# A change to a kernel

A Trainium2 kernel in Tile. Each change is traced through the code before it is run; then its result is given, and at the end why.

## The inputs

From the reference program:

~~~python
D_MODEL = 1024
BATCH = 1
SEQ = 128
DEPTH = 2
DEC_BATCH = 1
DEC_SEQ = 512
PAST_LEN = 128
GRID_W = 64
N_EVEN = (DEPTH + 1) // 2
N_ODD = DEPTH // 2
N_MOD = 9
D_FF = 2816
EPS = 1e-6
CONV_CH = D_MODEL // 2
CONV_W = 31
HG_HEADS = 4
HG_KDIM = 128
HG_VDIM = 128
HG_WIDTH = HG_HEADS * HG_KDIM
HG_CHUNK = 64
EVEN_IN = 2 * CONV_CH + 5 * HG_WIDTH
EVEN_MIX = CONV_CH + HG_HEADS * HG_VDIM
N_HEADS = 16
N_KV_HEADS = 4
HEAD_DIM = 64
GROUP = N_HEADS // N_KV_HEADS
WINDOW = 128
BLOCK = 128
ODD_IN = (N_HEADS + 2 * N_KV_HEADS) * HEAD_DIM
ROPE_AX = HEAD_DIM // 2
ROPE_BASE = 10000.0
kernel_name = 'hybrid_diffusion_conv_hgrn2_swa_step'
F32 = jnp.float32
_drawn_inputs = setup_inputs
def setup_inputs(seed: int = 0) -> dict:
    key = jax.random.key(seed)
    ks = jax.random.split(key, 26)
    nrm = lambda k, shape, s: jax.random.normal(k, shape, F32) * s
    return {
        'x_prompt': nrm(ks[0], (BATCH, SEQ, D_MODEL), 1.0),
        'x_sample': nrm(ks[1], (DEC_BATCH, DEC_SEQ, D_MODEL), 1.0),
        'c': nrm(ks[2], (DEC_BATCH, D_MODEL), 1.0),
        'state_hgrn': nrm(ks[3], (DEC_BATCH, N_EVEN, 2, HG_HEADS, HG_KDIM, HG_VDIM), 0.5),
        'cache_k': nrm(ks[4], (DEC_BATCH, N_ODD, PAST_LEN, N_KV_HEADS, HEAD_DIM), 1.0),
        'cache_v': nrm(ks[5], (DEC_BATCH, N_ODD, PAST_LEN, N_KV_HEADS, HEAD_DIM), 1.0),
        'c_ctx': nrm(ks[6], (D_MODEL,), 1.0),
        'w_mod': nrm(ks[7], (DEPTH, D_MODEL, N_MOD * D_MODEL), 0.5 * D_MODEL ** -0.5),
        'b_mod': nrm(ks[8], (DEPTH, N_MOD * D_MODEL), 0.02),
        'norm_g': 1.0 + nrm(ks[9], (DEPTH, 3, D_MODEL), 0.05),
        'ffn_w_in': nrm(ks[10], (DEPTH, 2, D_MODEL, 2 * D_FF), D_MODEL ** -0.5),
        'ffn_w_out': nrm(ks[11], (DEPTH, 2, D_FF, D_MODEL), D_FF ** -0.5),
        'ev_w_in': nrm(ks[12], (N_EVEN, D_MODEL, EVEN_IN), D_MODEL ** -0.5),
        'ev_w_out': nrm(ks[13], (N_EVEN, EVEN_MIX, D_MODEL), EVEN_MIX ** -0.5),
        'conv_w': nrm(ks[14], (N_EVEN, CONV_W, CONV_CH), CONV_W ** -0.5),
        'conv_b': nrm(ks[15], (N_EVEN, CONV_CH), 0.02),
        'conv_ln_g': 1.0 + nrm(ks[16], (N_EVEN, CONV_CH), 0.05),
        'conv_ln_b': nrm(ks[17], (N_EVEN, CONV_CH), 0.02),
        'hg_lb_raw': nrm(ks[18], (2, DEPTH + 1, HG_WIDTH), 0.5),
        'hg_norm_g': 1.0 + nrm(ks[19], (N_EVEN, HG_VDIM), 0.05),
        'od_w_in': nrm(ks[20], (N_ODD, D_MODEL, ODD_IN), D_MODEL ** -0.5),
        'od_w_out': nrm(ks[21], (N_ODD, N_HEADS * HEAD_DIM, D_MODEL), (N_HEADS * HEAD_DIM) ** -0.5),
        'q_norm_g': 1.0 + nrm(ks[22], (N_ODD, HEAD_DIM), 0.05),
        'k_norm_g': 1.0 + nrm(ks[23], (N_ODD, HEAD_DIM), 0.05),
        'sinks': nrm(ks[24], (N_ODD, N_HEADS), 0.5),
    }
def setup_inputs(seed=0):
    import zlib
    import numpy as np
    out = dict(_drawn_inputs(seed))
    spreads = {}
    factors = {'state_hgrn': 8.0,
     'cache_k': 4.079,
     'cache_v': 3.157,
     'conv_b': 8.0,
     'conv_ln_g': 6.819,
     'conv_ln_b': 8.0,
     'hg_norm_g': 7.774,
     'q_norm_g': 8.0,
     'sinks': 64.0}
    for name, (base, spread) in spreads.items():
        noise = np.random.default_rng([zlib.crc32(name.encode()), seed]).standard_normal(out[name].shape)
        drawn = base * np.exp(spread * noise) if base else spread * noise
        out[name] = __import__('jax').numpy.asarray(drawn.astype(out[name].dtype))
    for name, factor in factors.items():
        out[name] = (out[name] * factor).astype(out[name].dtype)
    return out
~~~

## The kernel

This version passes the check below. Parts that the changes do not touch are left out, as marked.

~~~python
import collections
from contextlib import ExitStack
import concourse.bass as bass
import concourse.tile as tile
from concourse import mybir
from concourse._compat import with_exitstack
F32 = mybir.dt.float32
F32R = mybir.dt.float32r
I32 = mybir.dt.int32
U8 = mybir.dt.uint8
AF = mybir.ActivationFunctionType
ALU = mybir.AluOpType
AX = mybir.AxisListType
P = 128
D = 1024
KD = D // P
TP, TS = 128, 512
T = TP + TS
# ... lines 19 to 25 stand in the diff
CONV_W = 31
N_PAIRS, N_SLOTS, N_WIDE = 16, 18, 6
WIDE = T + 45
AHEAD = 400
# ... lines 30 to 36 stand in the diff
ODD_START = (1, 1, 0, 0)
LAG, GROUPS = 1, (1, 2, 1)
STEP, NORM_STEP = 2800, 3500
SPLIT_AHEAD = 100
EPS = 1e-6
EVEN_ORDER = "b0 a0 a1 q0 s0 c1 g0 q1 d0 s1 c2 g1 c3 n0 q2 d1 s2 v1 g2 q3 d2 s3 g3 x0 e0 m06 d3 m68".split()
NEG = -1.0e30
R_COND, R_BMOD, R_NG, R_CB, R_CG, R_CLB, R_LB, R_HG, R_QK, R_CW = 0, 16, 160, 208, 212, 216, 220, 244, 245, 247
N_ROWS = 371
def segments(c0, n):
    out = []
    if c0 < TP:
        out.append((c0, min(TP, c0 + n) - c0, 0))
    s = max(c0, TP)
# ... lines 51 to 56 stand in the diff
class Trunk:
    def __init__(self, ctx, tc, i, o):
        self.tc, self.nc, self.i, self.o = tc, tc.nc, i, o
# ... lines 60 to 67 stand in the diff
        self.held = {}
        self.tmp = pool("tmp", 3)
        self.small = pool("small", 2)
        self.psum = ctx.enter_context(tc.tile_pool(name="psum", bufs=1, space=bass.MemoryType.PSUM))
        self.fillers, self.points = [], []
# ... lines 73 to 78 stand in the diff
        j = self.free_pairs.pop(0)
        self.held[name] = ("pair", j)
        return self.slots.tile([P, 2, T], dtype, tag=f"pair{j}", name=name)
    def two(self, name, dtype):
        if self.free_pairs:
            t = self.pair(name, dtype)
            return t[:, 0], t[:, 1]
        self.held[name] = ("two", None)
        return self.slot(f"{name}hi", dtype), self.slot(f"{name}lo", dtype)
    def slot(self, name, dtype=F32, n=T):
        assert name not in self.held, name
        if n > T:
            j = next(j for j in self.free_slots if j < N_WIDE)
            self.free_slots.remove(j)
            self.held[name] = ("slot", j)
            return self.slots.tile([P, WIDE], dtype, tag=f"slot{j}", name=name)[:, :n]
        never = float("inf")
        halves = [x for x in self.halves if x[2] == dtype]
        age = {"half": self.freed["half", halves[0][0], halves[0][1]] if halves else never,
               "slot": self.freed["slot", self.free_slots[0]] if self.free_slots else never,
               "pair": self.freed["pair", self.free_pairs[0]] if self.free_pairs else never}
        order = ("slot", "half", "pair")
        if self.spread_out:
            order = sorted(order, key=age.get) if dtype == F32 else ("slot", "half", "pair")
            if dtype == F32 and len(self.free_slots) <= KEPT:
                order = sorted(("half", "pair"), key=age.get) + ["slot"]
        kind = next(k for k in order if age[k] < never)
        if kind == "slot":
            j = next((j for j in self.free_slots if j >= N_WIDE and not self.spread_out), self.free_slots[0])
            self.free_slots.remove(j)
            self.held[name] = ("slot", j)
            return self.slots.tile([P, WIDE if j < N_WIDE else T], dtype, tag=f"slot{j}", name=name)[:, :n]
        if kind == "half":
            half = halves[0]
            self.halves.remove(half)
        else:
            j = self.free_pairs.pop(0)
            t = self.slots.tile([P, 2, T], dtype, tag=f"pair{j}", name=name)
            half = (j, 0, dtype, t)
            self.halves.append((j, 1, dtype, t))
            self.freed["half", j, 1] = self.freed["pair", j]
        self.held[name] = ("half", half)
        return half[3][:, half[1], :n]
    def free(self, *names):
        for name in names:
            kind, j = self.held.pop(name)
            if kind == "two":
                self.free(f"{name}hi", f"{name}lo")
                continue
            if kind == "all":
                self.free(*j)
                continue
            self.clock += 1
            if kind == "half":
                self.halves.append(j)
                self.freed["half", j[0], j[1]] = self.clock
                kind, j = "pair", j[0]
                both = [x for x in self.halves if x[0] == j]
                if len(both) < 2:
                    continue
                self.halves = [x for x in self.halves if x[0] != j]
            self.freed[kind, j] = self.clock
            (self.free_slots if kind == "slot" else self.free_pairs).append(j)
    def banks(self, n_mm, n_acc=0, n_mod=0):
        n_aux = 8 - n_mm - n_acc - n_mod
        self.bank, b = {}, 0
        for kind, n in (("mod", n_mod), ("mm", n_mm), ("acc", n_acc), ("aux", n_aux)):
            self.bank[kind] = list(range(b, b + n))
            b += n
    def ps(self, kind, name):
        ring = self.bank[kind]
        ring.append(ring.pop(0))
        return self.psum.tile([P, 512], F32, tag=f"bank{ring[-1]}", name=name)
    def mm(self, name):
        return self.ps("mm", name)
    def aux(self, name):
        return self.ps("aux", name)
    def fill(self, n=1):
# ... lines 157 to 165 stand in the diff
    def constants(self):
        nc, c, i = self.nc, self.const, self.i
        self.ident = c.tile([P, P], F32, name="ident")
        nc.sync.dma_start(out=self.ident, in_=i["ident"])
        self.one = c.tile([P, 1], F32, name="one")
        nc.gpsimd.memset(self.one, 1.0)
        self.zero = c.tile([P, 1], F32, name="zero")
        nc.gpsimd.memset(self.zero, 0.0)
        self.eps = c.tile([P, 1], F32, name="eps")
        nc.gpsimd.memset(self.eps, EPS)
        self.eps5 = c.tile([P, 1], F32, name="eps5")
        nc.gpsimd.memset(self.eps5, 1e-5)
        self.ones_d = c.tile([P, 1], F32, name="ones_d")
        nc.gpsimd.memset(self.ones_d, 1.0 / D)
# ... lines 180 to 190 left out
        self.modv = [c.tile([P, 9, KD, 2], F32, name=f"modv{l}") for l in range(2)]
        self.modA = c.tile([P, 6, KD, 2], F32, name="modA")
# ... lines 193 to 198 left out
        ps = self.aux(f"vps{b}")
        nc.tensor.transpose(ps[:, 0:n], vr[0:n, :], self.ident[0:n, 0:n])
        nc.scalar.copy(out=self.vecs[:, b * P:b * P + n], in_=ps[:, 0:n])
        self.free(f"vr{b}")
    def load_x(self):
        nc, i = self.nc, self.i
        self.xt = self.xp.tile([P, KD, T], F32, name="x")
        self.X = [self.xt[:, k, :] for k in range(KD)]
        rows = []
        for b in range(NB):
            src = i["x_prompt"][0] if b == 0 else i["x_sample"][0, (b - 1) * P:b * P, :]
# ... lines 210 to 216 left out
    def transpose_x(self, rows):
        nc = self.nc
        sums = self.small.tile([P, 16], F32, tag="rs", name="xsum", bufs=4)
        for b in range(NB):
            for h in range(2):
                sq = self.tmp.tile([P, 512], F32, tag="tmp", name="xsq")
                nc.scalar.activation(out=sq, in_=rows[b][h], func=AF.Square,
                                     accum_out=sums[:, h * NB + b:h * NB + b + 1])
                ps = self.mm(f"xps{b}_{h}")
                for j in range(4):
                    nc.tensor.transpose(ps[:, j * P:(j + 1) * P], rows[b][h][:, j * P:(j + 1) * P], self.ident)
                nc.vector.tensor_copy(self.xt[:, h * 4:h * 4 + 4, b * P:(b + 1) * P],
                                      ps.rearrange("p (j t) -> p j t", t=P))
                self.free(f"xr{b}_{h}")
        r = self.small.tile([P, 16], F32, tag="rs", name="r_x", bufs=4)
        r = r[:, 0:NB]
        nc.vector.tensor_tensor(out=r, in0=sums[:, 0:NB], in1=sums[:, NB:2 * NB], op=ALU.add)
# ... lines 234 to 243 stand in the diff
        self.cond32 = self.slot("cond32", n=KD * 32).rearrange("p (k c) -> p k c", c=32)
        nc.gpsimd.memset(self.cond32, 0.0)
        nc.gpsimd.memset(self.pick, 0.0)
        nc.gpsimd.memset(self.pick[:, 1:2], 1.0)
        for c in range(2):
            for out in (self.cond32, self.cond):
                nc.scalar.activation(out=out[:, :, c], in_=self.vecs[:, R_COND + c * KD:R_COND + (c + 1) * KD],
                                     func=AF.Silu)
    def mod_piece(self, l, slot, q):
        nc = self.nc
        ps = self.aux(f"mps{l}_{slot}_{q}")
        for kh in range(2):
            raw = self.load_w(self.i["w_mod"][l, kh * 512:(kh + 1) * 512, slot * D + q * 256:slot * D + (q + 1) * 256],
                              f"wm{l}_{slot}_{q}_{kh}")
            for j in range(4):
                nc.tensor.matmul(ps[32 * j:32 * j + 32, 0:256], lhsT=self.cond32[:, kh * 4 + j, :], rhs=raw[:, j, :],
                                 start=(kh == 0), stop=(kh == 1), tile_position=(0, 32 * j), skip_group_check=True)
        sb = self.tmp.tile([P, 512], F32, tag="tmp", name=f"msb{l}_{slot}_{q}")[:, 0:256]
        nc.scalar.copy(out=sb, in_=ps[:, 0:256])
        for t in range(2):
            nc.tensor.transpose(ps[:, 256 + t * P:256 + (t + 1) * P], sb[:, t * P:(t + 1) * P], self.ident)
        ks = slice(2 * q, 2 * q + 2)
        nc.vector.tensor_reduce(out=self.modv[l][:, slot, ks, :],
                                in_=ps[:, 256:512].rearrange("p (t j c) -> p t c j", j=4, c=32)[:, :, 0:2, :],
                                axis=AX.X, op=ALU.add)
        self.mod_use(l, slot, ks)
    def mod_step(self, l, slot, k):
# ... lines 271 to 274 left out
        for c in range(2):
            for j in range(2):
                acc, part = self.mod_acc[l, slot][c][j], w[:, 0, j * 512:(j + 1) * 512]
                col = self.cond[:, k, c:c + 1]
# ... lines 279 to 282 left out
    def mod_sum(self, l, slot):
        nc = self.nc
        ps = self.ps("mod", f"mps{l}_{slot}")
        acc = self.mod_acc.pop((l, slot))
# ... lines 287 to 292 left out
        sb = self.tmp.tile([P, 512], F32, tag="tmp", name=f"msb{l}_{slot}")[:, 0:256]
        nc.scalar.copy(out=sb, in_=ps[:, 0:256])
        for t in range(2):
            nc.tensor.transpose(ps[:, 256 + t * P:256 + (t + 1) * P], sb[:, t * P:(t + 1) * P], self.ident)
        src = ps[:, 256:512].rearrange("p (t j c) -> p j t c", j=4, c=32)[:, :, :, 0:2]
        nc.vector.tensor_copy(self.modv[l][:, slot].rearrange("p (j t) c -> p j t c", t=2), src)
        self.mod_use(l, slot, slice(0, KD))
    def mod_use(self, l, slot, ks):
        nc = self.nc
        m = self.modv[l][:, slot, ks, :]
        nk = ks.stop - ks.start
        wide = lambda r: (self.vecs[:, r + ks.start:r + ks.stop].rearrange("p (k o) -> p k o", o=1)
                          .to_broadcast([P, nk, 2]))
        nc.vector.tensor_tensor(out=m, in0=m, in1=wide(R_BMOD + l * 72 + slot * KD), op=ALU.add)
        i, kind = divmod(slot, 3)
        n = l * 3 + i
        if kind == 1:
            nc.vector.scalar_tensor_tensor(out=self.modA[:, n, ks], in0=m, scalar=1.0, in1=wide(R_NG + n * KD),
                                           op0=ALU.add, op1=ALU.mult)
        if kind == 2:
            nc.vector.tensor_scalar(out=self.modG[:, n, ks], in0=m, scalar1=(1.0 if i == 1 else 0.5), scalar2=None,
# ... lines 314 to 322 stand in the diff
            nc.scalar.activation(out=self.acc[:, c0:c0 + n], in_=self.X[0][:, c0:c0 + n], func=AF.Square)
            return
        if k >= KD - self.apart:
            if c == 0:
                self.accs.append(self.slot(f"apart{k}"))
            a = self.accs[k - KD + self.apart]
            nc.scalar.activation(out=a[:, c0:c0 + n], in_=self.X[k][:, c0:c0 + n], func=AF.Square)
            return
        sq = self.tmp.tile([P, 512], F32, tag="tmp", name="sq")
        nc.scalar.activation(out=sq[:, 0:n], in_=self.X[k][:, c0:c0 + n], func=AF.Square)
        nc.gpsimd.tensor_tensor(out=self.acc[:, c0:c0 + n], in0=self.acc[:, c0:c0 + n], in1=sq[:, 0:n], op=ALU.add)
    def rstd(self, sq_tiles, blocks, scale_col, eps, name, eng=None):
        nc = self.nc
        ps = self.aux(f"rs_{name}")
        m = len(blocks)
        for j, t0 in enumerate(blocks):
            for a, (s, s0) in enumerate(sq_tiles):
                nc.tensor.matmul(ps[:, j:j + 1], lhsT=s[:, t0 - s0:t0 - s0 + P], rhs=scale_col,
                                 start=(a == 0), stop=(a == len(sq_tiles) - 1), skip_group_check=True)
        r = self.small.tile([P, 16], F32, tag="rs", name=f"r_{name}", bufs=4)
        if eng:
            nc.scalar.activation(out=r[:, 0:m], in_=ps[:, 0:m], func=AF.Identity, bias=eps)
            self.inv_root(r[:, 0:m], r[:, 0:m], 1.0, name, eng)
        else:
            nc.scalar.activation(out=r[:, 0:m], in_=ps[:, 0:m], func=AF.Sqrt, bias=eps)
            nc.vector.reciprocal(out=r[:, 0:m], in_=r[:, 0:m])
        return r
    def inv_root(self, r, x, scale, name, eng=None):
# ... lines 351 to 354 left out
        tt = lambda out, a, b: eng.tensor_tensor(out=out, in0=a, in1=b, op=ALU.mult)
        nc.vector.tensor_scalar(out=y.bitcast(I32), in0=x.bitcast(I32), scalar1=-0.5, scalar2=float(0x5F1FFFF9),
                                op0=ALU.mult, op1=ALU.add)
        def add_times(out, a, c, b):
            if eng is nc.vector:
                eng.scalar_tensor_tensor(out=out, in0=a, scalar=c, in1=b, op0=ALU.add, op1=ALU.mult)
            else:
                eng.tensor_scalar(out=a, in0=a, scalar1=c, scalar2=None, op0=ALU.add)
# ... lines 363 to 365 left out
        eng.tensor_scalar(out=t, in0=t, scalar1=-0.703952253, scalar2=0.703952253 * 2.38924456,
                          op0=ALU.mult, op1=ALU.add)
        tt(y, t, y)
        tt(t, y, y)
        tt(t, t, x)
# ... lines 371 to 385 stand in the diff
    def norm_apply(self, n, c, pb, ks):
        nc = self.nc
        c0, w = CHUNKS[c]
        shift = self.modv[n // 3][:, 3 * (n % 3)]
        for k in ks:
            if c == 0:
                self.hhi[k], self.hlo[k] = self.two(f"h{k}", F32R)
            t = self.tmp.tile([P, 512], F32, tag="tmp", name="nt")
            for s0, sn, g in segments(c0, w):
                a = slice(s0 - c0, s0 - c0 + sn)
                b = slice(s0, s0 + sn)
                nc.vector.scalar_tensor_tensor(out=t[:, a], in0=self.X[k][:, b], scalar=self.modA[:, n, k, g:g + 1],
                                               in1=pb[:, a], op0=ALU.mult, op1=ALU.mult)
                nc.scalar.activation(out=self.hhi[k][:, b], in_=t[:, a], func=AF.Identity,
                                     bias=shift[:, k, g:g + 1])
# ... lines 401 to 407 stand in the diff
        nk, w = ap.shape[0] // P, ap.shape[1]
        with self.tc.high_priority(offset=AHEAD):
            raw = self.rawp.tile([P, KD * P], F32, tag="raw", name=f"raw_{name}")[:, 0:nk * w]
            raw = raw.rearrange("p (k m) -> p k m", m=w)
            self.nc.sync.dma_start(out=raw, in_=ap.rearrange("(k p) m -> p k m", p=P))
        return raw
    def split_w(self, raw, name):
# ... lines 415 to 421 stand in the diff
    def split_w_slots(self, raw, name):
        nk = raw.shape[1]
        view = lambda a: a.rearrange("p (k m) -> p k m", m=P)
        parts, names = ([], []), []
        with self.tc.high_priority(offset=AHEAD):
            def slot():
                names.append(f"{name}_{len(names)}")
                return view(self.slot(names[-1], F32R))
            a = min(nk, 5)
# ... lines 431 to 434 left out
            rest = nk - a
# ... lines 436 to 444 left out
        self.held[name] = ("all", names)
        return parts
    def split_x(self, src, hi, lo):
        nc = self.nc
        nc.scalar.copy(out=hi, in_=src)
        nc.vector.tensor_tensor(out=lo, in0=src, in1=hi.bitcast(F32), op=ALU.subtract)
    def product(self, *args):
        run(self.product_steps(*args))
    def product_steps(self, ps, w, x, c0, n):
        nc = self.nc
        (whi, wlo), (xhi, xlo) = w, x
        nk = len(xhi)
        for k in range(nk):
            terms = ((whi, xhi), (whi, xlo), (wlo, xhi))
            for j, (a, b) in enumerate(terms):
                self.last_mm = nc.tensor.matmul(ps, lhsT=a[k], rhs=b[k][:, c0:c0 + n],
                                                start=(k == 0 and j == 0), stop=(k == nk - 1 and j == 2))
            yield
    def ffn_first(self, l, which, j):
        w = self.i["ffn_w_in"][l, which]
        return [(w[:, o + j * P:o + (j + 1) * P], f"w{nm}{l}{which}_{j}") for nm, o in (("g", 0), ("u", DFF))]
    def prefetch(self):
        for ap, name in self.upcoming:
            self.ready[name] = self.split_w_slots(self.load_w(ap, name), name)
        self.upcoming = []
    def weights(self, ap, name):
        return self.ready.get(name) or self.split_w(self.load_w(ap, name), name)
    def done(self, name):
# ... lines 473 to 518 stand in the diff
                xs = self.X[m][:, s0:s0 + sn]
                nc.vector.scalar_tensor_tensor(out=xs, in0=ps[:, s0 - c0:s0 - c0 + sn],
# ... lines 521 to 527 stand in the diff
                self.tick()
        if final:
            self.apart = APART[len(xhi)]
        tail, slotted = TAILS[len(xhi)] if final and not last else (0, 0)
        if tail:
            self.prefetch()
        for m in range(KD - tail):
            wt = weights(m)
            for c in range(2):
                yield from tile_chunk(m, c, wt)
            if final and last:
                self.store_y(m)
            self.point()
        if tail:
            ms = range(KD - tail, KD)
            wts = [weights(m, j < slotted) for j, m in enumerate(ms)]
            if tail < KD:
                self.root_table(self.X[KD - tail - 1][:, 0:1])
            for m, wt in zip(ms, wts):
                yield from tile_chunk(m, 0, wt)
            pb = self.norm_stats(n + 1, 0)
# ... lines 549 to 560 stand in the diff
    def store_y(self, m):
        nc, o = self.nc, self.o
        if m > 1:
            self.free(f"y{m - 2}")
        y = self.slot(f"y{m}")
        for c, (c0, n) in enumerate(CHUNKS):
            ps = self.aux(f"yp{m}_{c}")
            for t in range(c0, c0 + n, P):
                nc.tensor.transpose(ps[:, t - c0:t - c0 + P], self.X[m][:, t:t + P], self.ident)
            if c == 0:
                nc.scalar.copy(out=y[:, c0:c0 + n], in_=ps[:, 0:n])
# ... lines 572 to 578 left out
        for t0, n in CHUNKS:
# ... lines 580 to 587 left out
    def project_tokens(self, w_ap, dst, name):
        nc = self.nc
        ws = [self.split_w(self.load_w(w_ap[kh * 512:(kh + 1) * 512, :], f"{name}{kh}"), f"{name}{kh}")
              for kh in range(2)]
        for b in (3, 4, 0, 1, 2):
            ps = self.mm(f"pt_{name}{b}")
            for k in range(KD):
                hi, lo = (a[k % 4] for a in ws[k // 4])
# ... lines 596 to 605 left out
    def even_constants(self):
# ... lines 607 to 613 left out
        raw = self.vecs[:, R_LB:R_LB + 24].rearrange("p (d j h) -> p d j h", d=2, j=3)
# ... lines 615 to 636 left out
        col = lambda j: self.vecs[:, R_CW + j * 4 + ct:R_CW + j * 4 + ct + 1]
# ... lines 638 to 672 left out
    def background(self, last=False):
# ... lines 674 to 691 left out
    def drain(self, jobs, last):
# ... lines 693 to 698 left out
        for c0, n in chunks:
# ... lines 700 to 707 left out
        acc = self.slot("cacc", n=T + 15)
# ... lines 709 to 720 left out
        for t0, n in CHUNKS:
# ... lines 722 to 737 left out
        for ps, t0, n in self.project(wq, f"q{h}"):
# ... lines 739 to 752 left out
        for ps, t0, n in self.project(w[:, 3072 + h * P:3072 + (h + 1) * P], f"g{h}"):
# ... lines 754 to 756 left out
    def hgrn_scan(self, h, qf, gates):
# ... lines 758 to 767 left out
        ks = self.slot(f"ks{h}")
# ... lines 769 to 815 left out
        jobs = [(0, 0), (1, 0), (0, 1), (0, 2), (0, 3), (1, 4), (1, 3), (1, 2)]
# ... lines 817 to 877 left out
        for t0, n in ((0, 512), (512, 128)):
            pb = self.aux(f"hgb{h}_{t0}")
# ... lines 880 to 883 left out
    def even_mixer(self, n):
# ... lines 885 to 899 left out
        for step in EVEN_ORDER:
            kind, j = step[0], int(step[1:])
            if kind == "b":
                first = values(0), self.conv_tile(0, w, True)
# ... lines 904 to 922 left out
            elif kind == "x":
                self.free_h()
            elif kind == "m":
                k0, k1 = int(step[1]), int(step[2])
                if k1 == KD:
                    self.banks(6, 0, 1)
                run(self.mix_out(self.i["ev_w_out"][0], n, k0, k1, names))
            else:
                self.scans.append((j, self.hgrn_scan(j, qf[j], gs)))
    def mix_out(self, w, n, k0, k1, names):
        hi, lo = zip(*[self.two(f"m{k}", F32R) for k in range(k0, k1)])
        for k in range(k0, k1):
            self.split_x(self.mix[k], hi[k - k0], lo[k - k0])
# ... lines 936 to 941 stand in the diff
        nc.sync.dma_start(out=self.sink, in_=i["sinks"].to_broadcast([P, 16]))
        self.nsink = c.tile([P, 16], F32, name="nsink")
        nc.vector.tensor_scalar(out=self.nsink, in0=self.sink, scalar1=-1.0, scalar2=None, op0=ALU.mult)
    def rope(self, x, name):
        nc = self.nc
# ... lines 947 to 949 left out
        nc.vector.tensor_tensor(out=sw, in0=sw, in1=self.sin, op=ALU.mult)
        nc.gpsimd.tensor_tensor(out=s, in0=s, in1=self.cos, op=ALU.mult)
        nc.vector.tensor_tensor(out=s, in0=s, in1=sw, op=ALU.add)
        self.free(f"sw_{name}")
    def odd_tables(self):
        nc = self.nc
        self.band = self.pair("band").rearrange("p d t -> p (d t)")[:, 0:768]
# ... lines 957 to 960 left out
    def odd_values(self, w):
        nc, o = self.nc, self.o
        pairs = [self.slot(f"av{j}", n=512) for j in range(3)]
# ... lines 964 to 967 left out
    def odd_keys(self, w, i, fine=False):
# ... lines 969 to 986 left out
        for t0, n in CHUNKS:
            pb = self.aux(f"kb{i}_{t0}")
# ... lines 989 to 994 left out
        nk = self.slot(f"nk{i}", n=P)
        nc.scalar.copy(out=nk, in_=pk[:, 0:P])
# ... lines 997 to 1005 left out
        for e in range(2):
            own, other = slice(64 * e, 64 * e + 64), slice(64 - 64 * e, 128 - 64 * e)
            for src, c0, n in runs:
                if c0 < 0:
                    hi, lo = kpr[:, e, 0, :], kpr[:, e, 1, :]
                else:
                    hi, lo = khi[e][:, c0:c0 + n], klo[e][:, c0:c0 + n]
# ... lines 1013 to 1020 left out
        sq = self.tmp.tile([P, 512], F32, tag="tmp", name=f"sq_{name}")
# ... lines 1022 to 1042 left out
        st = [self.slot(f"qs{i}_{e}", F32R) for e in range(2)]
# ... lines 1044 to 1055 left out
        (khi, klo, kpr), (st, r), ke = self.keys[i // 4], self.q[i], (i // 2) % 2
# ... lines 1057 to 1097 left out
    def attend_values(self, i, b):
# ... lines 1099 to 1101 left out
            self.po, self.pp = self.ps("acc", f"ao{i}"), self.ps("acc", f"aop{i}")
            self.mix[i] = self.slot(f"am{i}")
        for j, vi in enumerate(vb):
            for e in range(2):
                g = (2 * i + e) // 4
                c = slice(64 * e, 64 * e + 64)
                nc.tensor.matmul(self.pp[c, 0:P] if b == 0 else self.po[c, (b - 1) * P:b * P],
                                 lhsT=self.v[vi][:, g * 64:(g + 1) * 64], rhs=self.sc[2 * i + e, b][:, j * P:(j + 1) * P],
                                 start=(j == 0), stop=(j == len(vb) - 1), tile_position=(0, 64 * e),
                                 skip_group_check=True)
# ... lines 1112 to 1116 left out
    def attend_sums(self, i):
# ... lines 1118 to 1120 left out
        nc.scalar.copy(out=rw.rearrange("p (b d) -> p b d", d=64),
                       in_=sm.rearrange("p (b o) -> p b o", o=1).to_broadcast([P, 2 * NB, 64]))
        for t0, n in CHUNKS:
            pb = self.aux(f"ab{i}_{t0}")
# ... lines 1125 to 1130 left out
    def odd_mixer(self, n):
        w = self.i["od_w_in"][0]
        self.mix, self.keys, self.q, self.st, self.sc = [None] * KD, {}, {}, {}, {}
# ... lines 1134 to 1136 left out
        for part in ODD_START:
# ... lines 1138 to 1161 left out
        for t in range(-LAG, KD * NB + 2):
# ... lines 1163 to 1165 left out
            if t > NB and t % NB == 1:
                step(lambda i, b: self.attend_sums(i), t - 2, 0)
        run(fill)
# ... lines 1169 to 1171 left out
        run(self.mix_out(self.i["od_w_out"][0], n, KD // 2, KD, names))
    def run(self):
        with self.tc.high_priority(offset=FIRST):
            self.constants()
            self.vec_block(0)
            self.conditions()
            self.vec_block(1)
# ... lines 1179 to 1218 stand in the diff
    Trunk(ctx, tc, ins, outs).run()
_PASS = ["x_prompt", "x_sample", "state_hgrn", "cache_k", "cache_v", "w_mod", "ffn_w_in", "ffn_w_out", "ev_w_in",
         "ev_w_out", "od_w_in", "od_w_out", "sinks"]
_OUTS = {"y_prompt": (1, 128, 1024), "y_sample": (1, 512, 1024), "new_state": (1, 1, 2, 4, 128, 128),
         "new_k": (1, 1, 128, 4, 64), "new_v": (1, 1, 128, 4, 64)}
def _constants():
# ... lines 1225 to 1264 left out
~~~

## The check

Each version is built for the chip and then run in the instruction-level simulator with its race detector on. The run must end, and the outputs must be finite and agree with the reference within bounds. A version can fail by a data race, a semaphore race, a deadlock, NaN or inf, wrong values, a read of memory that it has not written, or a refusal by the build. The simulator fills memory that was never written with NaN and refuses most reads of bytes that still belong to an earlier tile. Tile gives a tile its slot at its first write; tiles of one tag take their slots in the order in which the code first writes them, while other ready work may be reordered; a deadlock over slots is found when the kernel is built.

## Change 1, to the kernel above

~~~diff
--- before.py
+++ after.py
@@ -19,7 +19,9 @@
 CH = 384
 CHUNKS = ((CH, T - CH), (0, CH))
 DFF = 2816
-PARTS = ((0, 8), (8, 8), (16, 6))
+HALVES = ((320, 320), (0, 320))
+HW = 320
+PARTS = ((0, 6), (6, 6), (12, 6), (18, 4))
 HEADS = 4
 LEVELS = 7
 NB = T // P
@@ -30,7 +32,9 @@
 FIRST = 100000
 PE_TICKS = 0.32
 TAILS = {6: (3, 2), 4: (4, 3), 2: (7, 6)}
-EARLY, EARLY_TILES = 0, 2
+START_PAIRS = 3
+IN_SHARE = 0.4
+POST_AHEAD = 200
 KEPT = 10
 APART = {6: 2, 4: 3, 2: 4}
 SKIP = 2
@@ -51,6 +55,10 @@
     if c0 + n > s:
         out.append((s, c0 + n - s, 1))
     return out
+def cut(n):
+    return CHUNKS if n % 3 == 1 else HALVES
+def blocks(c0, w):
+    return [min(t, c0 + w - P) for t in range(c0, c0 + w, P)]
 def run(steps):
     for _ in steps:
         pass
@@ -60,8 +68,9 @@
         pool = lambda name, bufs: ctx.enter_context(tc.tile_pool(name=name, bufs=bufs))
         self.const = pool("const", 1)
         self.xp = pool("xp", 1)
-        self.rawp = pool("raw", 6)
-        self.wp = pool("w", 3)
+        self.rawp = pool("raw", 4)
+        self.wp = pool("w", 6)
+        self.stp = pool("st", 6)
         self.slots = pool("slots", 1)
         self.free_slots, self.free_pairs, self.halves = list(range(N_SLOTS)), list(range(N_PAIRS)), []
         self.freed, self.clock, self.spread_out = collections.defaultdict(int), 0, False
@@ -73,6 +82,8 @@
         self.upcoming, self.ready, self.mod_acc = [], {}, {}
         self.scans, self.norm = [], []
         self.hhi, self.hlo = [None] * KD, [None] * KD
+        self.full, self.B, self.operand = {}, {}, []
+        self.early = {}
         self.banks(6, 0, 1)
     def pair(self, name, dtype=F32):
         assert name not in self.held, name
@@ -157,9 +168,14 @@
         for _ in range(n):
             if self.fillers:
                 self.fillers.pop(0)()
-    def plan(self, n, points, skip):
-        points -= skip
-        self.points = [0] * skip + [-(-n * (p + 1) // points) + (-n * p // points) for p in range(points)]
+    def plan(self, n, shares):
+        total, at, done = sum(shares), 0.0, 0
+        self.points = []
+        for share in shares:
+            at += share
+            upto = min(n, int(n * at / total + 0.999))
+            self.points.append(upto - done)
+            done = upto
     def point(self):
         if self.points:
             self.fill(self.points.pop(0))
@@ -234,10 +250,12 @@
         nc.scalar.activation(out=r, in_=r, func=AF.Sqrt, scale=1.0 / D, bias=self.eps)
         nc.vector.reciprocal(out=r, in_=r)
         pb = []
-        for c, (c0, w) in enumerate(CHUNKS):
+        for c, (c0, w) in enumerate(HALVES):
             pb.append(self.ps("acc", f"nb0_{c}"))
-            for b in range(c0 // P, (c0 + w) // P):
-                self.spread(r[:, b:b + 1], pb[c][:, b * P - c0:b * P - c0 + P])
+            for b in range(NB):
+                t0, t1 = max(b * P, c0), min(b * P + P, c0 + w)
+                if t0 < t1:
+                    self.spread(r[:, b:b + 1], pb[c][:, t0 - c0:t1 - c0], t0 - b * P)
         return pb
     def conditions(self):
         nc = self.nc
@@ -314,9 +332,8 @@
                                     op0=ALU.mult)
     def mod_slot(self, l, slot):
         return [(lambda k=k: self.mod_step(l, slot, k)) for k in range(KD)] + [lambda: self.mod_sum(l, slot)]
-    def square_into(self, k, c):
-        nc = self.nc
-        c0, n = CHUNKS[c]
+    def square_into(self, k, c0, n, c):
+        nc = self.nc
         if k == 0:
             if c == 0:
                 self.acc, self.accs = self.slot("acc"), []
@@ -371,15 +388,22 @@
         eng.tensor_scalar(out=u, in0=t, scalar1=0.375 * scale, scalar2=-1.25 * scale, op0=ALU.mult, op1=ALU.add)
         tt(u, u, t)
         add_times(r, u, 1.875 * scale, y)
-    def spread(self, col, out):
-        self.nc.tensor.transpose(out, col.to_broadcast([P, P]), self.ident)
+    def spread(self, col, out, first=0):
+        n = out.shape[1]
+        if n == P:
+            self.nc.tensor.transpose(out, col.to_broadcast([P, P]), self.ident)
+        else:
+            self.nc.tensor.matmul(out, lhsT=col.to_broadcast([P, P]), rhs=self.ident[:, first:first + n], start=True,
+                                  stop=True, skip_group_check=True)
     def norm_stats(self, n, c):
-        c0, w = CHUNKS[c]
-        blocks = list(range(c0, c0 + w, P))
-        r = self.rstd([(a, 0) for a in (self.acc, *self.accs)], blocks, self.ones_d, self.eps, f"n{n}_{c}")
+        c0, w = cut(n)[c]
+        starts = blocks(c0, w)
+        r = self.rstd([(a, 0) for a in (self.acc, *self.accs)], starts, self.ones_d, self.eps, f"n{n}_{c}")
         pb = self.mm(f"nb{n}_{c}")
-        for j, t0 in enumerate(blocks):
-            self.spread(r[:, j:j + 1], pb[:, t0 - c0:t0 - c0 + P])
+        done = c0
+        for j, t0 in enumerate(starts):
+            self.spread(r[:, j:j + 1], pb[:, done - c0:t0 + P - c0], done - t0)
+            done = t0 + P
         if c == 1:
             self.free("acc", *[f"apart{k}" for k in range(KD - self.apart, KD)])
         return pb
@@ -401,7 +425,52 @@
                 nc.vector.scalar_tensor_tensor(out=self.hlo[k][:, b], in0=t[:, a], scalar=shift[:, k, g:g + 1],
                                                in1=self.hhi[k][:, b].bitcast(F32), op0=ALU.add, op1=ALU.subtract)
     def norm_chunk(self, n, c):
-        self.norm_apply(n, c, self.norm_stats(n, c), range(KD))
+        self.norm_part(n, c, self.norm_stats(n, c), range(KD))
+    def norm_part(self, n, c, pb, ks):
+        if n % 3 == 1:
+            self.norm_apply(n, c, pb, ks)
+        else:
+            for q in range(ks.start // 2, ks.stop // 2):
+                self.norm_pair(n, c, pb, q)
+    def norm_pair(self, n, c, pb, q):
+        nc = self.nc
+        t0, w = HALVES[c]
+        shift = self.modv[n // 3][:, 3 * (n % 3)]
+        if c == 0:
+            self.full[q] = self.pair(f"hf{q}").rearrange("p d t -> p (d t)")
+        f = self.full[q].rearrange("p (c t) -> p c t", t=HW)
+        for k, col in ((q, (0, 1)[c]), (q + 4, (3, 2)[c])):
+            for s0, sn, g in segments(t0, w):
+                a = slice(s0 - t0, s0 - t0 + sn)
+                nc.vector.scalar_tensor_tensor(out=f[:, col, a], in0=self.X[k][:, s0:s0 + sn],
+                                               scalar=self.modA[:, n, k, g:g + 1], in1=pb[:, a],
+                                               op0=ALU.mult, op1=ALU.mult)
+                nc.scalar.activation(out=f[:, col, a], in_=f[:, col, a], func=AF.Identity, bias=shift[:, k, g:g + 1])
+        def parts(name, src):
+            hi, lo = (self.slot(f"{name}{p}{q}", F32R) for p in ("hi", "lo"))
+            view = lambda a: a.rearrange("p (c t) -> p c t", t=HW)
+            self.split_x(src, view(hi), view(lo))
+            self.operand += [f"{name}hi{q}", f"{name}lo{q}"]
+            return [(hi[:, c * HW:(c + 1) * HW], lo[:, c * HW:(c + 1) * HW]) for c in range(2)]
+        if c == 0:
+            self.B["11", q], self.B["21", q] = parts("bc", f[:, 0:4:3])
+            return
+        flat = self.full[q]
+        t = self.slot(f"t13_{q}"), self.slot(f"t24_{q}")
+        nc.vector.tensor_tensor(out=t[0], in0=flat[:, HW:3 * HW], in1=flat[:, 0:2 * HW], op=ALU.subtract)
+        nc.gpsimd.tensor_tensor(out=t[1][:, 0:HW], in0=t[0][:, HW:], in1=f[:, 0], op=ALU.add)
+        nc.gpsimd.tensor_tensor(out=t[1][:, HW:], in0=f[:, 3], in1=t[1][:, 0:HW], op=ALU.subtract)
+        view = lambda a: a.rearrange("p (c t) -> p c t", t=HW)
+        self.B["T1", q], self.B["T3", q] = parts("tc", view(t[0]))
+        b = self.slot(f"bd{q}", F32R)
+        self.operand.append(f"bd{q}")
+        self.B["22", q] = b[:, 0:HW], b[:, HW:]
+        self.split_x(f[:, 2], *self.B["22", q])
+        self.B["T2", q], self.B["T4", q] = parts("td", view(t[1]))
+        self.free(f"hf{q}", f"t13_{q}", f"t24_{q}")
+    def free_operand(self):
+        self.free(*self.operand)
+        self.operand = []
     def free_h(self):
         self.free(*[f"h{k}" for k in range(KD)])
     def load_w(self, ap, name):
@@ -415,7 +484,7 @@
         nc = self.nc
         nk, w = raw.shape[1:]
         with self.tc.high_priority(offset=SPLIT_AHEAD):
-            hi, lo = (self.wp.tile([P, KD * P], F32R, tag=f"w{t}", name=f"w{t}_{name}")[:, 0:nk * w]
+            hi, lo = (self.wp.tile([P, KD * P], F32R, tag="w", name=f"w{t}_{name}")[:, 0:nk * w]
                       .rearrange("p (k m) -> p k m", m=w) for t in ("hi", "lo"))
             self.split_x(raw, hi, lo)
         return [hi[:, k] for k in range(nk)], [lo[:, k] for k in range(nk)]
@@ -473,46 +542,123 @@
         if self.ready.pop(name, None):
             self.free(name)
     def ffn(self, l, which, n, last):
-        nc = self.nc
         w_out = self.i["ffn_w_out"][l, which]
+        pairs = {}
+        mm = self.bank["mm"]
+        ring = {"b": mm[0:3], "c": mm[3:5], "a": mm[5:6]}
+        g = {}
+        def bank(kind, name):
+            ring[kind].append(ring[kind].pop(0))
+            return self.psum.tile([P, 512], F32, tag=f"bank{ring[kind][-1]}", name=name)[:, 0:HW]
+        def do(j, i):
+            p = pairs.setdefault(j, dict(done=set()))
+            for r, nm in enumerate(("gate", "up")):
+                if nm not in p and (r == 0 or i not in (1, 2)):
+                    p[nm] = self.early.pop((j, nm), None)
+                    if p[nm] is None:
+                        p[nm] = self.load_w(*self.ffn_first(l, which, j)[r])
+            self.strassen(p, j, i, bank, g)
+        jobs, ends = [], {}
         for part, (f0, fn) in enumerate(PARTS):
-            ghi, glo = [], []
-            def weights(j):
-                return [(self.weights(*x), x[1]) for x in self.ffn_first(l, which, j)]
-            def tile_chunk(j, w, c):
-                (wg, gname), (wu, uname) = w
-                c0, cw = CHUNKS[c]
-                if c == 0:
-                    hi, lo = self.two(f"g{j}", F32R)
-                    ghi.append(hi)
-                    glo.append(lo)
-                hi, lo = ghi[j - f0], glo[j - f0]
-                pg, pu = self.mm("pg")[:, :cw], self.mm("pu")[:, :cw]
-                self.product(pg, wg, (self.hhi, self.hlo), c0, cw)
-                self.product(pu, wu, (self.hhi, self.hlo), c0, cw)
-                s = self.tmp.tile([P, 512], F32, tag="tmp", name="sil")[:, 0:cw]
-                nc.scalar.activation(out=s, in_=pg, func=AF.Silu)
-                nc.vector.tensor_tensor(out=s, in0=s, in1=pu, op=ALU.mult)
-                self.split_x(s, hi[:, c0:c0 + cw], lo[:, c0:c0 + cw])
-                if c == 1:
-                    self.done(gname)
-                    self.done(uname)
-                    self.point()
-            for j in range(f0, f0 + fn):
-                w = weights(j)
-                for c in range(2):
-                    tile_chunk(j, w, c)
-            if part == 2:
-                self.free_h()
-            run(self.project_out(w_out[f0 * P:(f0 + fn) * P, :], ghi, glo, n, final=(part == 2), last=last))
-            self.free(*[f"g{j}" for j in range(f0, f0 + fn)])
+            js = list(range(f0, f0 + fn))
+            if part == 0:
+                first = js[:START_PAIRS]
+                jobs += [(j, i) for j in first for i in (1, 2)]
+                jobs += [(first[0], i) for i in (5, 6, 3, 7)]
+                for j, nxt in zip(first, first[1:]):
+                    jobs += [(nxt, 5), (j, 4), (nxt, 6), (nxt, 3), (nxt, 7)]
+                nxt = js[START_PAIRS]
+                jobs += [(nxt, 1), (first[-1], 4)] + [(nxt, i) for i in (5, 6, 2, 7, 3, 4)]
+                js = js[START_PAIRS + 1:]
+            jobs += [(j, i) for j in js for i in (1, 5, 6, 2, 7, 3, 4)]
+            ends[len(jobs)] = part
+        for at, (j, i) in enumerate(jobs):
+            do(j, i)
+            if i == 4:
+                self.point()
+                if (l, which, j) in self.pieces:
+                    self.mod_piece(*self.pieces.pop((l, which, j)))
+                    if not self.pieces:
+                        self.free("cond32")
+            if at + 1 in ends:
+                part = ends[at + 1]
+                f0, fn = PARTS[part]
+                if part == len(PARTS) - 1:
+                    self.free_operand()
+                js = range(f0, f0 + fn)
+                run(self.project_out(w_out[f0 * P:(f0 + fn) * P, :], [g[j][0] for j in js], [g[j][1] for j in js], n,
+                                     final=(part == len(PARTS) - 1), last=last))
+                self.free(*[f"g{j}" for j in js])
+        if not last:
+            self.norm_chunk(n + 1, 1)
+    def strassen(self, p, j, i, bank, g):
+        nc = self.nc
+        a11, a12 = p["gate"][:, 0:4], p["gate"][:, 4:8]
+        if "up" in p:
+            a21, a22 = p["up"][:, 0:4], p["up"][:, 4:8]
+        def summed(name, x, y, op):
+            t = self.slot(f"{name}_{j}", n=512).rearrange("p (k m) -> p k m", m=P)
+            nc.vector.tensor_tensor(out=t, in0=x, in1=y, op=op)
+            p[name] = t
+            return t
+        with self.tc.high_priority(offset=SPLIT_AHEAD):
+            if i == 5:
+                src = summed("S1", a21, a22, ALU.add)
+            elif i == 6:
+                src = summed("S2", p["S1"], a11, ALU.subtract)
+            elif i == 7:
+                src = summed("S3", a11, a21, ALU.subtract)
+            elif i == 3:
+                src = summed("S4", a12, p["S2"], ALU.subtract)
+            else:
+                src = a11 if i == 1 else a12 if i == 2 else a22
+            w = self.wp.tile([P, KD * P], F32R, tag="w", name=f"ws{i}_{j}").rearrange("p (k m) -> p k m", m=P)
+            self.split_x(src, w[:, 0:4], w[:, 4:8])
+            if i == 6:
+                self.free(f"S1_{j}")
+            elif i == 7:
+                self.free(f"S3_{j}")
+            elif i == 3:
+                self.free(f"S2_{j}", f"S4_{j}")
+        kind = {1: "b", 6: "b", 7: "b", 4: "b", 5: "c", 3: "c", 2: "a"}[i]
+        if i in (1, 5, 2):
+            p[kind] = bank(kind, f"p{kind}")
+        ps = p[kind]
+        x = {1: "11", 2: "21", 3: "22", 4: "T4", 5: "T1", 6: "T2", 7: "T3"}[i]
+        for k in range(4):
+            xhi, xlo = self.B[x, k]
+            for t, (a, b) in enumerate(((w[:, k], xhi), (w[:, k], xlo), (w[:, 4 + k], xhi))):
+                nc.tensor.matmul(ps, lhsT=a, rhs=b, start=(i in (1, 5, 2) and k == 0 and t == 0),
+                                 stop=(k == 3 and t == 2), skip_group_check=True)
+        with self.tc.high_priority(offset=POST_AHEAD):
+            if i in (1, 5, 6):
+                p[i] = t = self.stp.tile([P, HW], F32, tag="st", name=f"st{i}")
+                nc.scalar.copy(out=t, in_=ps)
+            elif i == 4:
+                nc.vector.tensor_tensor(out=p[1], in0=p[1], in1=ps, op=ALU.mult)
+                self.hidden(g, j, 0, p[1])
+            else:
+                t = p[{2: 1, 7: 5, 3: 6}[i]]
+                nc.vector.tensor_tensor(out=t, in0=t, in1=ps, op=ALU.add)
+                if i != 7:
+                    nc.scalar.activation(out=t, in_=t, func=AF.Silu)
+                if i == 3 and 7 in p["done"] or i == 7 and 3 in p["done"]:
+                    nc.vector.tensor_tensor(out=p[6], in0=p[6], in1=p[5], op=ALU.mult)
+                    self.hidden(g, j, 1, p[6])
+        p["done"].add(i)
+    def hidden(self, g, j, c, s):
+        if j not in g:
+            g[j] = self.two(f"g{j}", F32R)
+        hi, lo = g[j]
+        t0 = HALVES[c][0]
+        self.split_x(s, hi[:, t0:t0 + HW], lo[:, t0:t0 + HW])
     def project_out(self, w, xhi, xlo, n, final, last=False):
         nc = self.nc
         def weights(m, slotted=False):
             raw = self.load_w(w[:, m * P:(m + 1) * P], f"o{n}_{m}")
             return (self.split_w_slots if slotted else self.split_w)(raw, f"o{n}_{m}")
         def tile_chunk(m, c, wt):
-            c0, cw = CHUNKS[c]
+            c0, cw = cut(n + 1)[c]
             ps = self.mm("po")[:, :cw]
             yield from self.product_steps(ps, wt, (xhi, xlo), c0, cw)
             for s0, sn, g in segments(c0, cw):
@@ -521,7 +667,7 @@
                                                scalar=self.modG[:, n, m, g:g + 1], in1=xs,
                                                op0=ALU.mult, op1=ALU.add)
             if final and not last:
-                self.square_into(m, c)
+                self.square_into(m, c0, cw, c)
             if self.scans or self.norm:
                 self.pe_time += cw * 3 * len(xhi) * PE_TICKS
                 self.dve_time += cw + 120
@@ -549,12 +695,11 @@
             k = 0
             for j, (m, wt) in enumerate(zip(ms, wts)):
                 k1 = (KD * (j + 1)) // tail
-                self.norm_apply(n + 1, 0, pb, range(k, k1))
+                self.norm_part(n + 1, 0, pb, range(k, k1))
                 yield from tile_chunk(m, 1, wt)
                 if j < slotted:
                     self.free(f"o{n}_{m}")
                 k = k1
-            self.norm_chunk(n + 1, 1)
     def root_table(self, after):
         r = self.small.tile([P, 16], F32, tag="rs", name="root", bufs=4)
         self.nc.scalar.activation(out=r[:, 0:1], in_=after, func=AF.Sqrt, scale=0.0, bias=self.eps)
@@ -936,6 +1081,8 @@
             self.free(names[k])
         yield from self.project_out(w[k0 * P:k1 * P, :], hi, lo, n, final=(k1 == KD))
         self.free(*[f"m{k}" for k in range(k0, k1)])
+        if k1 == KD:
+            self.norm_chunk(n + 1, 1)
     def odd_constants(self):
         nc, c, i = self.nc, self.const, self.i
         self.sink = c.tile([P, 16], F32, name="sink")
@@ -1179,40 +1326,38 @@
             rows = self.load_x()
         self.bank = {"mm": [1, 2, 3, 4], "acc": [5, 6], "aux": [0, 7]}
         pb = self.transpose_x(rows)
-        for q in range(4):
+        for j, q in enumerate((0, 2, 1, 3)):
+            if j == 3:
+                for r, nm in enumerate(("gate", "up")):
+                    self.early[0, nm] = self.load_w(*self.ffn_first(0, 0, 0)[r])
             for s in (1, 0):
                 self.mod_piece(0, s, q)
-            if q == EARLY:
-                for j in range(EARLY_TILES):
-                    self.upcoming += self.ffn_first(0, 0, j)
-                self.prefetch()
-            for c in range(2):
-                self.norm_apply(0, c, pb[c], (2 * q, 2 * q + 1))
-        self.free("cond32")
+            if j % 2:
+                for c in range(2):
+                    for k in (j - 1, j):
+                        self.norm_pair(0, c, pb[c], k)
         self.banks(6, 0, 1)
         slots = lambda l, which: [f for s in which for f in self.mod_slot(l, s)]
-        points = sum(fn for _, fn in PARTS) + 3 * KD - TAILS[PARTS[-1][1]][0]
-        for l, which, mods in ((0, 0, [(0, (2, 4, 3, 5, 7, 6, 8))]), (0, 1, [(1, (1, 0, 2, 4, 3))]),
+        pieces = [((0, 0), (0, 2)), ((0, 1), (0, 8)), ((1, 0), (1, 2))]
+        self.pieces = {(*at, j): (*what, j) for at, what in pieces for j in range(4)}
+        shares = [x for part, (f0, fn) in enumerate(PARTS) for x in
+                  [IN_SHARE] * fn + [1.0] * (KD if part < len(PARTS) - 1 else KD - TAILS[fn][0])]
+        for l, which, mods in ((0, 0, [(0, (4, 3, 5, 7, 6))]), (0, 1, [(1, (1, 0, 4, 3))]),
                                (1, 0, [(1, (5, 7, 6, 8))]), (1, 1, [])):
             for ml, ms in mods:
                 self.fillers += slots(ml, ms)
             if (l, which) == (0, 0):
                 self.fillers.append(lambda: (self.vec_block(2), self.even_constants(), self.odd_constants()))
-            for j in range(KD, len(self.fillers) - 1, KD + 1):
-                self.fillers[j:j + 2] = self.fillers[j + 1], self.fillers[j]
-            self.plan(len(self.fillers), points, SKIP if l + which else 0)
+            self.plan(len(self.fillers), shares)
             if (l, which) == (0, 0):
                 w = self.i["ev_w_in"][0]
                 self.upcoming = [(w[:, c:c + P], nm) for c, nm in ((512, "cg0"), (0, "ca0"))]
             if (l, which) == (1, 0):
                 self.upcoming = [(self.i["od_w_in"][0][:, 1024:1024 + P], "ok0")]
-            if (l, which) == (0, 1):
-                self.upcoming = self.ffn_first(1, 0, 0)
             if (l, which) == (1, 1):
                 self.banks(6)
             self.ffn(l, which, 3 * l + 2 * which, (l, which) == (1, 1))
             if which == 0:
-                self.upcoming = self.ffn_first(l, 1, 0)
                 (self.even_mixer, self.odd_mixer)[l](3 * l + 1)
 @with_exitstack
 def trunk_kernel(ctx: ExitStack, tc: tile.TileContext, ins, outs):
~~~

### Trace

1. Hunks in order.
- Constants: `HALVES`, `HW`, four `PARTS`, `START_PAIRS`.
- `cut`, `blocks`: new index helpers.
- Pools: `raw` 6 to 4, `w` to one tag of 6, new `st` of 6.
- Dictionaries `full`, `B`, `early`, list `operand`; `plan` takes shares.
- `transpose_x`, `spread`, `norm_stats`: 320-column halves and a part-block matmul.
- `norm_part`, `norm_pair`: slot tiles `hf`, `bc`, `tc`, `bd`, `td`, `t13`, `t24`.
- `split_w`: tag `w`. `ffn`/`strassen`/`hidden`: PSUM rings b, c, a.
- `project_out`: `cut(n + 1)`; the second `norm_chunk` moves to its callers.
- `run`: mod pieces, early loads, fillers.

2. Space. `raw` loses 2 × 4096 = 8192 B per partition; `w` stays at six 4096 B tiles; `st` adds 6 × 1280 = 7680 B. The net is −512 B.

3. Does `spread` place the right token in each column? For (320,320), `blocks` gives 320, 448, 512. The first two spreads fill pb[0:128] and pb[128:256]. The third has done = 576, so it fills pb[256:320] with `first` = 64, giving r[64..127] of block 512, that is tokens 576..639. For (0,320) the blocks are 0, 128, 192, and the last again starts at 64. In `transpose_x`, block 2 is cut into `first` 64 for c=0 and `first` 0 for c=1. Every column is written before `norm_pair` reads it. The matmul contracts a broadcast column with identity columns, which yields the same value on all partitions. Its `start=True` clears only bits, and nothing accumulates in that bank.

4. Operand algebra. Columns of f: 0 = B11 (k=q, c=0), 1 = B12, 2 = B22, 3 = B21. `t[0] = flat[HW:3HW] - flat[0:2HW]` gives (B12−B11, B22−B12) = T1, T3. Then T2 = T3+B11 and T4 = B21−T2. `parts("bc", f[:, 0:4:3])` yields B11 and B21, both written at c=0. All names "11","21","22","T1".."T4" are set for q 0..3 before `ffn`. GpSimd touches only SBUF here.

5. Product algebra. Bank b collects P1, then S2·T2, S3·T3, A22·T4. Bank c collects S1·T1, then S4·B22. Bank a holds A12·B21. The snapshots are P1, P5 and U2 = P1+P6. Job 2 gives P1+P2 = gate half 0. Job 7 gives P5 plus U3 = up half 1. Job 3 gives U2+P5+P3 = gate half 1. Job 4 reads U3 + A22(B21−T2) = up half 0. The sign of T4 is reversed, and job 4 adds, which agrees. `HALVES[0]` is tokens 320..639, matching c=0.

6. Are the PSUM flags right? `start` is set only for jobs 1, 5, 2 at the first term; each bank carries one group and its output covers 128 partitions. The Trainium skill says a matmul without the first flag adds where the bit is set, and that a synchronised mid-group read is allowed. The ACT copy of P1 and the later P6 matmul touch one bank, and Tile orders them.

7. Does the job order respect these dependences? First trips: (0,1)(0,2)(1,1)(1,2)(2,1)(2,2)(0,5)(0,6)(0,3)(0,7)(1,5)(0,4)(1,6)... Ring b gives pairs 0,1,2 three banks; pair 3 opens at (3,1), after (0,4), so bank b0 is done. Ring c has two: (2,5) follows (0,3). Later trips run 1,5,6,2,7,3,4. S1 precedes S2, which precedes S4. For job 3 after 7, `7 in p["done"]` fires; in the first pairs job 7 comes second and `3 in done` fires. Each half goes to `hidden` once.

8. Can four `raw` buffers lock? gate0, up0, gate1, gate2 fill all four. up1, at (1,5), needs gate0 released: its last reader is S3 at (0,7), earlier. up2, at (2,5), needs up0 or gate1, whose last readers are (0,4) and (1,7), earlier. At (0,4) gate1, gate2 and up1 are live, leaving one for fillers and `mod_piece`, which finish each tile before the next. The early pair leaves two for the last mod pieces, enough.

9. Six `st` tiles: at (1,5) the sixth is taken; by then p5 and p6 of pair 0 are finished at (0,7). At (2,5) pair 1's p5 and p6 are also finished. No job's first matmul depends on an `st` tile that follows it, so no cycle forms.

10. Slot count in units of T: 32 from pairs plus 18. Operands hold 7 × 4 = 28, six g tiles 12, S tiles at most 2, `cond32` 1, mod accumulators about 4: 47 of 50. The accumulator lines are left out. Frees come after last uses: `hf`, `t13`, `t24` after `parts("td")`; operands after the last job.

11. Tail with `tail` 7: ranges (0,1),(1,2)..(6,8) give q0 at j=1, q1 at j=3, q2 at j=5, q3 at j=6. The sixth "po" after pb, at j=5, reuses pb's bank while q3 still reads pb at j=6. Does it cycle? q3 needs only X columns of half 0, already complete, and slots. q3's reads of pb write only its `hf` pair, and `free_pairs` is first in, first out; weights of j ≤ 4 do not need pb's bank. The j=5 matmul waits and q3 goes ahead.

12. Modulation. Order 0,2,1,3 gives k 0,1,4,5 before pairs 0,1, and the rest before pairs 2,3. Slot 2 pieces finish at (3,4), before the first `project_out` reads `modG`; the same holds for (0,8) and (1,2). Fillers: 6×3+4 in-jobs points and 24+4 projection points match `shares`, and the last share rounds up to n, so slots 3, 4 exist before norm 1. `cond32` is freed only at the last piece, in the third FFN, after its last read; it stays held through the even mixer, whose slot lines are partly left out.

13. `cut(n + 1)` and the norm agree: norms 1 and 4 use `CHUNKS`, others `HALVES`. The moved `norm_chunk` runs after every final non-last projection: in `ffn` under `not last`, in `mix_out` under `k1 == KD`. `acc` is freed there.

14. Weighing: no fault found in the printed lines. Residual risk lies in slot exhaustion or a slot deadlock within unseen mixer lines. The riskiest new access is the reuse of pb's bank in the tail; the independence of q3's reads of pb from chunk j=5 closes it. The forecast is that the version passes.

Verdict before the run: it passes the check (chance of passing: 77 in 100).

### Result

The version passed the check. It also gave the right result on a Trainium2 chip.

## Why change 1 passed

A near version deadlocked:

~~~text
DeadlockException: Deadlock detected!
Tile raw_wg00_2_602 (needed by I-603, InstDMACopy from kernel.py::481) is waiting for a slot of tag 'raw' of pool 'raw' (bufs=4); all of that tag's slots are held by raw_wg00_0_424, raw_wg00_1_562, raw_wu00_0_426, raw_wu00_1_564.
Tile vr2_5206 (needed by I-5207, InstDMACopy from kernel.py::214) is waiting for a slot of tag 'slot12' of pool 'slots' (bufs=1); all of that tag's slots are held by bchi2_472.
Tile mask0_5212 (needed by I-5213, InstDMACopy from kernel.py::755) is waiting for a slot of tag 'slot13' of pool 'slots' (bufs=1); all of that tag's slots are held by bclo2_473.
[cut]
~~~

From that version to this one (the hunks that bear on the fault; 2 others are left out):

~~~diff
--- before.py
+++ after.py
@@ -553,10 +551,12 @@
             ring[kind].append(ring[kind].pop(0))
             return self.psum.tile([P, 512], F32, tag=f"bank{ring[kind][-1]}", name=name)[:, 0:HW]
-        def start(j):
-            pairs[j] = dict(done=set(), raw=self.early.pop(j, None) or self.pair_raw(l, which, j))
         def do(j, i):
-            if j not in pairs:
-                start(j)
-            self.strassen(pairs[j], j, i, bank, g)
+            p = pairs.setdefault(j, dict(done=set()))
+            for r, nm in enumerate(("gate", "up")):
+                if nm not in p and (r == 0 or i not in (1, 2)):
+                    p[nm] = self.early.pop((j, nm), None)
+                    if p[nm] is None:
+                        p[nm] = self.load_w(*self.ffn_first(l, which, j)[r])
+            self.strassen(p, j, i, bank, g)
         jobs, ends = [], {}
         for part, (f0, fn) in enumerate(PARTS):
@@ -594,6 +594,7 @@
     def strassen(self, p, j, i, bank, g):
         nc = self.nc
-        (gate, up) = p["raw"]
-        a11, a12, a21, a22 = gate[:, 0:4], gate[:, 4:8], up[:, 0:4], up[:, 4:8]
+        a11, a12 = p["gate"][:, 0:4], p["gate"][:, 4:8]
+        if "up" in p:
+            a21, a22 = p["up"][:, 0:4], p["up"][:, 4:8]
         def summed(name, x, y, op):
             t = self.slot(f"{name}_{j}", n=512).rearrange("p (k m) -> p k m", m=P)
@@ -611,5 +612,5 @@
                 src = summed("S4", a12, p["S2"], ALU.subtract)
             else:
-                src = {1: a11, 2: a12, 4: a22}[i]
+                src = a11 if i == 1 else a12 if i == 2 else a22
             w = self.wp.tile([P, KD * P], F32R, tag="w", name=f"ws{i}_{j}").rearrange("p (k m) -> p k m", m=P)
             self.split_x(src, w[:, 0:4], w[:, 4:8])
~~~

The place most likely to break was the `raw` ring, cut to four tiles while the first jobs of three pairs are interleaved: `jobs += [(j, i) for j in first for i in (1, 2)]`. Jobs 1 and 2 read only the gate weight (`a11`, `a12`), yet a gate tile stays live until job 7's `S3`, read from `a11` and `a21`.

The near version loaded gate and up together at a pair's first job. Pairs 0 and 1 then held four tiles, as the message lists: `raw_wg00_0`, `raw_wu00_0`, `raw_wg00_1`, `raw_wu00_1`. Job (2,1) asked for `raw_wg00_2`. None of the four could be released: their last readers are jobs 7 and 4 of pairs 0 and 1, which come after (2,1) in the code. That later jobs cannot overtake, likely because the `w` tiles are also first written in code order, is not spelled out by the message.

The passing version delays the up tile with `(r == 0 or i not in (1, 2))`. The first six jobs then hold three gates and up0, which is four. up1 comes at (1,5), after (0,7) has read gate0 for the last time; up2 comes at (2,5), after (0,4). The deciding rule, that one tag's tiles share `bufs` slots in first-write order, is the build's; the message shows its effect, four held slots and a fifth tile waiting.

The trace in hindsight. Step 8 decided it: it counts four held tiles and finds the releases at (0,7) and (0,4), which is what the near version lacked.

Step 8's "leaving one for fillers" holds too: once (0,4), the twelfth job, has read up0 for the last time, gate1, gate2 and up1 are live. gate3 is loaded only at (3,1), which comes just before (2,4) in `jobs += [(nxt, 1), (first[-1], 4)]`.

Step 10's accumulator count and step 12's `cond32` in the mixer rest on left-out lines; the pass settles both for the build. Step 11's reuse of pb's bank is settled likewise; step 14 calls that reuse new, but the kernel before the change already read pb at j=6, through `self.norm_apply(n + 1, 0, pb, range(k, k1))`.

To carry over. When a change shrinks a tile ring and interleaves several work items, list the live tiles at each job in code order and check that the tile whose slot each new tile takes has its last reader earlier, or a later one that can go ahead of the new tile, as q3 does in step 11.
